# A change to a kernel

A Trainium2 kernel in Tile. Each change is traced through the code before it is run; then its result is given, and at the end why.

## The inputs

From the reference program:

~~~python
D_MODEL = 2048
BATCH = 1
SEQ = 256
DEPTH = 1
N_MIXERS = 2
N_META = 16
CONV_WIDTH = 31
HEAD_DIM = 64
N_HEADS = D_MODEL // HEAD_DIM
N_KV_HEADS = N_HEADS // 8
GROUP = N_HEADS // N_KV_HEADS
WINDOW = 128
BLOCK = 128
N_BUCKETS = 32
MAX_DISTANCE = 128
D_FF = ((8 * D_MODEL + 3 * 256 - 1) // (3 * 256)) * 256
QKV_WIDTH = (N_HEADS + 2 * N_KV_HEADS) * HEAD_DIM
RMS_EPS = 1e-6
LN_EPS = 1e-5
NEG_INF = -1e30
CHUNK = 64
CONV_WIDTH_2 = 1024
CONV_K = 3
SGU_WIDTH = 1024
SGU_HEADS = 8
SGU_HEAD_DIM = SGU_WIDTH // SGU_HEADS
SGU_BLOCK = 128
N_BRANCH = 2
IN_COLS = 3 * CONV_WIDTH_2 + 2 * SGU_WIDTH + N_BRANCH * D_MODEL
N_GROUPS = 4
EXPERTS_PER_GROUP = 4
N_EXPERTS = N_GROUPS * EXPERTS_PER_GROUP
TOP_K_INNER = 2
D_EXPERT = D_MODEL // 4
EPS = 1e-6
_drawn_inputs = setup_inputs
def setup_inputs(seed=0):
    out = dict(first_inputs(seed))
    for name, value in second_inputs(seed + 1).items():
        if name != "x":
            out[name + "_2"] = value
    return out
def setup_inputs(seed=0):
    import zlib
    import numpy as np
    out = dict(_drawn_inputs(seed))
    spreads = {}
    factors = {'norm_ffn_post': 3.191,
     'norm_mix_g_2': 3.529,
     'sgu_ln_g_2': 8.0,
     'sgu_ln_b_2': 29.941,
     'sgu_b_s_2': 6.987,
     'norm_ffn_g_2': 4.716,
     'b_router_group_2': 4.571,
     'b_router_expert_2': 64.0,
     'norm_final_g_2': 7.892}
    for name, (base, spread) in spreads.items():
        noise = np.random.default_rng([zlib.crc32(name.encode()), seed]).standard_normal(out[name].shape)
        drawn = base * np.exp(spread * noise) if base else spread * noise
        out[name] = jnp.asarray(drawn.astype(out[name].dtype))
    for name, factor in factors.items():
        out[name] = (out[name] * factor).astype(out[name].dtype)
    return out
~~~

## The kernel

This version passes the check below. Parts that the changes do not touch are left out, as marked.

~~~python
from collections import deque
from contextlib import ExitStack
import concourse.bass as bass
import concourse.tile as tile
from concourse import mybir
F32 = mybir.dt.float32
F32R = mybir.dt.float32r
BF16 = mybir.dt.bfloat16
I32 = mybir.dt.int32
ACT = mybir.ActivationFunctionType
OP = mybir.AluOpType
AX = mybir.AxisListType.X
P = 128
D = 2048
KB = D // P
T = 256
META = 16
N0 = T + META
TAPS = 31
LEFT = TAPS - 1 - META
SHIFT = 48
FB = 44
FH = 24
CB = 8
NE = 16
CAP = 64
OFF = 1000
VECS = [("b_in", 32), ("w_dw", TAPS * KB), ("b_dw", KB), ("ln_g", KB), ("ln_b", KB), ("b_out", KB),
        ("mix_pre", KB), ("mix_post", KB), ("ffn_pre", KB), ("ffn_post", KB), ("mix_2", KB),
        ("ffn_2", KB), ("final", KB), ("conv_w", 24)]
VOFF, NV = {}, 0
for _name, _n in VECS:
    VOFF[_name] = NV
    NV += _n
RAW_BUFS, HI_BUFS, LO_BUFS = 4, 5, 4
FILL_GU, FILL_DOWN, FILL_GATHER = 0.5, 0.5, 0.1
FILL_LAST = 0.3
LEAD, TURN, LATE, ON_PE = 3, 15, 4, 27
PE_TAPS = {k: 1 for k in range(7, 14)}
MOE_HI, MOE_LO = 4, 3
class Stream:
    def __init__(self, nc, raw, parts, order):
        self.nc, self.raw, self.parts, self.order = nc, raw, parts, order
        self.ahead, self.limit = (HI_BUFS, LO_BUFS), 2 * len(order)
        self.loaded = self.n_high = self.n_low = self.pos = 0
        self.raws, self.highs, self.lows = {}, {}, {}
    def load(self, upto):
        while self.loaded < min(upto, len(self.order)):
            t = self.raw.tile([P, 2048], F32, tag="raw", name=f"raw{self.loaded}")
            self.nc.sync.dma_start(out=t, in_=self.order[self.loaded][0])
            self.raws[self.loaded] = t
            self.loaded += 1
    def source(self, half):
        i, s = divmod(half, 2)
        self.load(i + 1)
        return self.raws[i][:, s * 1024 : (s + 1) * 1024]
    def high_to(self, halves):
        while self.n_high < halves:
            hi = self.parts.tile([P, 1024], F32R, tag="hi", bufs=HI_BUFS, name=f"hi{self.n_high}")
            self.nc.scalar.copy(hi, self.source(self.n_high))
            self.highs[self.n_high] = hi
            self.n_high += 1
    def low_to(self, halves):
        while self.n_low < halves:
            i, s = divmod(self.n_low, 2)
            eng = self.nc.gpsimd if self.order[i][1] else self.nc.vector
            lo = self.parts.tile([P, 1024], F32R, tag="lo", bufs=LO_BUFS, name=f"lo{self.n_low}")
            eng.tensor_tensor(lo, self.source(self.n_low), self.highs[self.n_low].bitcast(F32), OP.subtract)
            self.lows[self.n_low] = lo
            self.n_low += 1
            if s == 1:
                del self.raws[i]
                self.load(i + 1 + RAW_BUFS)
    def split_to(self, half, back=0):
        self.high_to(min(half + self.ahead[0] - back, self.limit))
        self.low_to(min(half + self.ahead[1] - back, self.limit))
    def take(self, half, back=0):
        self.split_to(half, back)
        return self.highs.pop(half), self.lows.pop(half)
    def half(self):
        self.pos += 1
        return self.take(self.pos - 1)
    def two_halves(self):
        self.pos += 2
        return [self.take(self.pos - 2 + n, n) for n in range(2)]
class Later:
    def __init__(self):
        self.waiting, self.begun = deque(), []
    def add(self, gen, mark=None):
        self.waiting.append((gen, mark))
    def step(self, begin=True):
        if self.waiting and begin:
            self.begun.append(self.waiting.popleft())
        self.begun = [x for x in self.begun if next(x[0], StopIteration) is not StopIteration]
    def drain(self):
        while self.waiting or self.begun:
            self.step()
    def clear(self, mark):
        while any(m == mark for _, m in (*self.waiting, *self.begun)):
            self.step()
def network(ctx, tc, a, out):
    nc = tc.nc
    ctx.enter_context(tc.manual_schedule())
    pool = lambda name, bufs=1, c=ctx, **kw: c.enter_context(tc.tile_pool(name=name, bufs=bufs, reuse_waits="tile", **kw))
    psum = pool("psum", space=bass.MemoryType.PSUM)
    bank = [psum.tile([P, 512], F32, name=f"bank{i}") for i in range(8)]
    const = pool("const")
    raw = pool("raw", RAW_BUFS)
    parts = pool("parts")
    tmp = pool("tmp", 2)
    tw = pool("tw", 5)
    later = Later()
    order = []
    for j in range(0, KB, 2):
        seq = [(j, 0), (j, 1), (j + 1, 0), (j + 1, 1)]
        order += [(a["cw_in"][jj, c], True) for jj, c in seq]
    order += [(a["cw_out"][g, c], g == 0 and c < 2) for g in range(2) for c in range(8)]
    for f0, f1 in ((0, FH), (FH, FB)):
        order += [(a["gu"][g, c], False) for g in range(f0 // 4, f1 // 4) for c in range(8)]
# ... lines 120 to 130 left out
    def mm(o, l, r, start, stop):
        nc.tensor.matmul(o, l, r, start=start, stop=stop, skip_group_check=True)
    def turn(o, x, n=P):
        nc.tensor.transpose(o, x, idt[:n, :n])
    def three(o, w, x, first, last):
        (wh, wl), (xh, xl) = w, x
        mm(o, wh, xh, first, False)
        mm(o, wh, xl, False, False)
        mm(o, wl, xh, False, last)
    x0 = const.tile([P, KB, N0], F32, name="x0")
    vec = const.tile([P, NV], F32, name="vec")
# ... lines 142 to 147 left out
    V = lambda name, i: vec[:, VOFF[name] + i : VOFF[name] + i + 1]
    ones = const.tile([P, P], F32, name="ones")
    nc.vector.memset(ones, 1.0 / D)
    eps6, eps5 = const.tile([P, 1], F32, name="eps6"), const.tile([P, 1], F32, name="eps5")
    nc.vector.memset(eps6, 1e-6)
    nc.vector.memset(eps5, 1e-5)
    const.tile([P, SHIFT - 8], F32, name="shift")
    aH = const.tile([P, KB, N0], F32R, name="aH")
    aL = const.tile([P, KB, N0], F32R, name="aL")
    y = const.tile([P, KB, T], F32, name="y")
    acc = const.tile([P, 2, T], F32, name="acc")
    rb = const.tile([P, T], F32, name="rb")
    xH, xL = ([t[:].rearrange("p a t -> p (a t)")[:, k * T : (k + 1) * T] for k in range(KB)] for t in (aH, aL))
    xs = list(zip(xH, xL))
    def two_parts(hi, lo, x):
        nc.scalar.copy(hi, x)
        nc.vector.tensor_tensor(lo, x, hi.bitcast(F32), OP.subtract)
    def rsqrt(r, v, eps):
        nc.scalar.activation(r, v, ACT.Sqrt, bias=eps)
        nc.vector.reciprocal(r, r)
    def to_all(r, o):
        for th in range(2):
            mm(o[:, th * P : (th + 1) * P], r[:, th : th + 1].to_broadcast([P, P]), idt, th == 0, True)
# ... lines 171 to 174 left out
    for k in range(0, KB, 2):
        sq, more = (tA.tile([P, N0], F32, tag=f"sq0{n}", bufs=3, name=f"sq0_{k + n}") for n in range(2))
# ... lines 177 to 183 left out
    r0 = wA.tile([P, N0], F32, name="r0")
# ... lines 185 to 187 left out
    ramp = const.tile([P, P], F32, name="ramp")
    nc.gpsimd.iota(ramp, pattern=[[1, P]], base=0, channel_multiplier=-1, allow_small_or_imprecise_dtypes=True)
    glu = [wA.tile([P, LEFT + N0], F32, name=f"glu{i}") for i in range(3)]
    for g in glu:
        nc.gpsimd.memset(g[:, :LEFT], 0.0)
    def normed(k):
        u = tA.tile([P, N0], F32, tag="u0", bufs=3, name=f"u0_{k}")
        nc.vector.scalar_tensor_tensor(u, x0[:, k, :], V("mix_pre", k), r0, OP.mult, OP.mult)
        yield
        nc.scalar.copy(aH[:, k, :], u)
        yield
        nc.vector.tensor_tensor(aL[:, k, :], u, aH[:, k, :].bitcast(F32), OP.subtract)
    dw = y
    accs = wA.tile([P, T], F32, name="accs")
    cen = wA.tile([P, T], F32, name="cen")
    idt = const.tile([P, P], F32, name="idt")
    const.tile([P, 88], F32, name="level")
    on_pe = range(TAPS - ON_PE, TAPS)
    diag = wA.tile([P, len(on_pe), P], F32, name="diag")
    neg = wA.tile([P, P], F32, name="neg")
    ahead = Later()
    for k in range(KB):
        ahead.add(normed(k))
    def conv_in(j, c):
        pa, pg = bank[2 * (j % 2)][:, :N0], bank[2 * (j % 2) + 1][:, :N0]
        for s in range(2):
            hi, lo = stream.half()
            for kk in range(4):
                k = c * 8 + s * 4 + kk
                if j == 0:
                    ahead.step()
                for n, o in enumerate((pa, pg)):
                    sl = slice((2 * kk + n) * P, (2 * kk + n + 1) * P)
                    three(o, (hi[:, sl], lo[:, sl]), (aH[:, k, :], aL[:, k, :]), k == 0, k == KB - 1)
    def gated(j):
        pa, pg = bank[2 * (j % 2)][:, :N0], bank[2 * (j % 2) + 1][:, :N0]
        sg = tA.tile([P, N0], F32, tag="sg", name=f"sg{j}")
        nc.scalar.activation(sg, pg, ACT.Sigmoid, bias=V("b_in", KB + j))
        nc.vector.scalar_tensor_tensor(glu[j % 3][:, LEFT:], pa, V("b_in", j), sg, OP.add, OP.mult)
    early = [wA.tile([P, T], F32, name=f"early{n}") for n in range(2)]
    def tap(j, t):
        end = TAPS - PE_TAPS.get(j, 0)
        ta, gl = bank[4 + j % 2][:, :T], glu[j % 3][:, t : t + T]
        nc.vector.scalar_tensor_tensor(dw[:, j, :] if t == end - 1 else ta, gl, V("w_dw", j * TAPS + t), early[j % 2] if t == 1 else ta, OP.mult, OP.add)
    def taps(j, upto):
        p, gl = early[j % 2], glu[j % 3]
        nc.scalar.activation(p, gl[:, :T], ACT.Identity, scale=V("w_dw", j * TAPS), bias=V("b_dw", j))
        one = deque((j, t) for t in range(1, upto))
        two = deque((j - 1, t) for t in range(TURN, TAPS - PE_TAPS.get(j - 1, 0)) if j)
        for _ in range(min(LEAD, len(two))):
            tap(*two.popleft())
        while one or two:
            for x in (one, two):
                if x:
                    tap(*x.popleft())
    def taps_on_pe(j):
        o = bank[6][:, T:]
        for i, t in enumerate(range(TAPS - PE_TAPS[j], TAPS)):
            mm(o, diags[j][:, i, :], glu[j % 3][:, t : t + T], i == 0, False)
        mm(o, neg, cen, False, True)
        moved[j] = tA.tile([P, T], F32, tag="moved", name=f"moved{j}")
        nc.scalar.copy(moved[j], o)
    def diag_of(j):
        diags[j] = tA.tile([P, max(PE_TAPS.values()), P], F32, tag="diag", name=f"diag{j}")
        for i, t in enumerate(range(TAPS - PE_TAPS[j], TAPS)):
            nc.scalar.activation(diags[j][:, i, :], idt, ACT.Copy, scale=V("w_dw", j * TAPS + t))
    diags, moved = {}, {}
    HEAD = 4
    pc = bank[6][:, :T]
    means, squares = bank[7][:, 4:8], bank[7][:, :4]
    def token_sums(o, t, first, last):
        for th in range(2):
            mm(o[:, 2 * th : 2 * th + 2], t[:, th * P : (th + 1) * P], ones[:, :2], first and th == 0, last)
    def summed(k, eng):
        if k == HEAD:
            eng.tensor_copy(accs, dw[:, k, :])
        else:
            eng.tensor_tensor(accs, accs, dw[:, k, :], OP.add)
        sq = tA.tile([P, T], F32, tag="sq", name=f"sq{k}")
        nc.scalar.activation(sq, dw[:, k, :], ACT.Square)
        return sq
    def conv_stats(k):
        if k < 0:
            return []
        if k < HEAD:
            if k:
                nc.gpsimd.tensor_tensor(cen, cen if k > 1 else dw[:, 0, :], dw[:, k, :], OP.add)
            return []
        if k == HEAD:
            mm(pc, ones, cen, True, True)
            nc.scalar.activation(cen, pc, ACT.Copy, scale=float(KB / HEAD))
        return centred(k)
    def centred(b):
        nc.gpsimd.tensor_tensor(dw[:, b, :], dw[:, b, :], moved.pop(b, cen), OP.add if b in PE_TAPS else OP.subtract)
        return [(b, summed(b, nc.gpsimd))]
    def add_squares(got):
        for b, sq in got:
            token_sums(squares, sq, b == HEAD, False)
    for _ in range(4):
        ahead.step()
    for j in range(2):
        for c in range(2):
            conv_in(j, c)
        gated(j)
        taps(j, TURN)
    nc.vector.tensor_scalar(idt, ramp, 0.0, None, OP.is_equal)
    nc.vector.tensor_scalar(neg, idt, -1.0, None, OP.mult)
    got, got_head = [], []
    for j in range(2, KB):
# ... lines 297 to 307 left out
        if j >= KB - 5:
            for i, t in enumerate(on_pe):
                if i % 4 == j - (KB - 5):
                    nc.scalar.activation(diag[:, i, :], idt, ACT.Copy, scale=V("w_dw", (KB - 1) * TAPS + t))
        if j < KB - 1:
            taps(j, TURN if j < KB - 2 else LATE)
# ... lines 314 to 318 left out
    while any(rests):
        for r in rests:
            if r:
                j, n, t = r.popleft()
                o, start = sums[j, n], (j, n, t) in ((jb, 1, LATE + 1), (jl, 0, 1))
                nc.vector.scalar_tensor_tensor(o if r or n else dw[:, j, :], glu[j % 3][:, t : t + T], V("w_dw", j * TAPS + t),
                                               (cen if n else early[j % 2]) if start else o, OP.mult, OP.subtract if n and start else OP.add)
    nc.vector.tensor_tensor(dw[:, jb, :], dw[:, jb, :], sums[jb, 1], OP.add)
    last = bank[0][:, :T]
    for i, t in enumerate(on_pe):
        mm(last, diag[:, i, :], glu[jl % 3][:, t : t + T], i == 0, False)
        if i == 8:
            add_squares(got)
            got = conv_stats(KB - 3)
    mm(last, neg, cen, False, True)
    add_squares(got)
    token_sums(means, accs, False, False)
    nc.vector.tensor_tensor(dw[:, jl, :], dw[:, jl, :], last, OP.add)
    for k in (jb, jl):
        sq = tA.tile([P, T], F32, tag="sq", name=f"sq{k}")
# ... lines 339 to 341 left out
    mn, d2, rs = (wA.tile([P, 2], F32, name=n) for n in ("mn", "d2", "rs"))
    mean, rstd = bank[2][:, :T], bank[3][:, :T]
    nc.vector.tensor_copy(mn, means[:, ::2])
    nc.vector.tensor_tensor(d2, mn, mn, OP.mult)
    nc.vector.tensor_tensor(d2, squares[:, ::2], d2, OP.subtract)
    nc.scalar.activation(rs, d2, ACT.Sqrt, bias=eps5)
    to_all(mn, mean)
    over = lambda k: nc.vector.tensor_tensor(dw[:, k, :], dw[:, k, :], mean, OP.subtract)
    over(0)
    nc.vector.reciprocal(rs, rs)
    to_all(rs, rstd)
    nc.scalar.preload_act_table(ACT.Silu)
    def ln_silu(k):
        u = tA.tile([P, T], F32, tag="u1", bufs=3, name=f"u1_{k}")
        if k:
            over(k)
        nc.vector.tensor_tensor(u, dw[:, k, :], rstd, OP.mult)
        yield
        nc.scalar.activation(u, u, ACT.Silu, bias=V("ln_b", k), scale=V("ln_g", k))
        nc.scalar.copy(xH[k], u)
        yield
        nc.vector.tensor_tensor(xL[k], u, xH[k].bitcast(F32), OP.subtract)
    side = [1]
    def region(s, i):
        return bank[4 * s + i // 2][:, (i % 2) * T : (i % 2 + 1) * T]
    AHEAD = 3
    def take_side():
        s = side[0]
        side[0] ^= 1
        later.clear(s)
        return s
    def next_half():
        for x in (later, ahead):
            x.step()
        got = stream.half()
        for x in (later, ahead):
            x.step(False)
        return got
    def eight(n_chunks, operand, evac, width=1, pre=None, at=None, eager=False, between=None):
        s = take_side()
        done = lambda u: later.add(evac(u, *[region(s, u * width + n) for n in range(width)]), s)
        if pre is not None:
            for k in range(2 * n_chunks):
                ahead.add(pre(k))
            for k in range(2 * AHEAD):
                ahead.step(k % 2 == 0)
        for c in range(n_chunks):
            if c == n_chunks - 3:
                later.drain()
            if pre is not None and c == n_chunks - 1:
                ahead.drain()
            if c < n_chunks - 1:
                for n in range(2):
                    hi, lo = next_half()
                    if c or pre is None:
                        for i in range(8):
                            sl = slice(i * P, (i + 1) * P)
                            three(region(s, i), (hi[:, sl], lo[:, sl]), operand(2 * c + n, i), c == 0 and n == 0 and i % 2 == 0, False)
                        continue
                    for x in range(2):
                        for i in range(8):
                            sl = slice(i * P, (i + 1) * P)
                            xh, xl = operand(n, i)
                            if x == 0:
                                mm(region(s, i), hi[:, sl], xh, n == 0 and i % 2 == 0, False)
                                mm(region(s, i), lo[:, sl], xh, False, False)
                            else:
                                mm(region(s, i), hi[:, sl], xl, False, False)
            else:
                w = stream.two_halves()
                for begin in (True, False) * 2:
                    later.step(begin)
                for i in range(8):
                    for n, (hi, lo) in enumerate(w):
                        sl = slice(i * P, (i + 1) * P)
                        three(region(s, i), (hi[:, sl], lo[:, sl]), operand(2 * c + n, i), False, n == 1)
                    if eager and i % 2:
                        for u in range((i - 1) // width, i // width + 1):
                            done(u)
                            later.step()
                        if between is not None:
                            between(i)
            if at is not None:
                at(c, s)
        if not eager:
            for u in range(8 // width):
                done(u)
    plain = lambda k, i: xs[k]
    def stage(f):
        f()
        return
        yield
    lone = [const.tile([P, T], F32, name=f"lone{n}") for n in range(2)]
    count = [0]
    def square_to(o):
        if o % 8 == 0:
            return acc[:, o // 8, :]
        if o >= KB - 2:
            return lone[o - KB + 2]
        count[0] += 1
        return tmp.tile([P, T], F32, tag="sq", name=f"sq_{count[0]}")
    def add_square(sq, o, gpsimd=False):
        if o % 8 and o < KB - 2:
            n = o // 8
            (nc.gpsimd if n or gpsimd else nc.vector).tensor_tensor(acc[:, n, :], acc[:, n, :], sq, OP.add)
    def h_squares(k):
        yield
        if k == 0:
            nc.scalar.activation(acc, h[:, k : k + 2, :], ACT.Square)
            return
        count[0] += 1
        sq = tmp.tile([P, 2, T], F32, tag="sq2", bufs=1, name=f"sqb_{count[0]}")
        nc.scalar.activation(sq, h[:, k : k + 2, :], ACT.Square)
        yield
        nc.vector.tensor_tensor(acc, acc, sq, OP.add)
    def total(ps, halves):
        for n in range(halves):
            mm(ps, ones, acc[:, n, :], n == 0, n == halves - 1)
    def residual(gain, r, nxt):
        def pre(k):
            t = tw.tile([P, T], F32, tag="t", name=f"res{gain}{k}")
            nc.vector.scalar_tensor_tensor(t, y[:, k, :], V(gain, k), r, OP.mult, OP.mult)
            nc.vector.tensor_tensor(h[:, k, :], h[:, k, :], t, OP.add)
            yield
            nc.scalar.activation(xH[k], h[:, k, :], ACT.Copy, scale=V(nxt, k))
            yield
            nc.vector.scalar_tensor_tensor(xL[k], h[:, k, :], V(nxt, k), xH[k].bitcast(F32), OP.mult, OP.subtract)
        return pre
    def natural_sums(o, halves, more=()):
        terms = [acc[:, n, :] for n in range(halves)] + list(more)
        for n, t in enumerate(terms):
            for th in range(2):
                mm(o[:, 2 * th : 2 * th + 2], t[:, th * P : (th + 1) * P], ones[:, :2], th == 0 and n == 0, n == len(terms) - 1)
    def evac_co(g):
        def f(u, ps):
            o = g * 8 + u
            nc.vector.tensor_scalar(y[:, o, :], ps, V("b_out", o), None, OP.add)
            yield
            sq = square_to(o)
            nc.scalar.activation(sq, y[:, o, :], ACT.Square)
            yield
            add_square(sq, o)
        return f
    for g in range(2):
        eight(8, plain, evac_co(g), pre=ln_silu if g == 0 else None, eager=g == 1)
        if g == 0:
            nc.scalar.preload_act_table(ACT.Sqrt)
    later.drain()
    rp, rn = (const.tile([P, 2], F32, name=n) for n in ("rp", "rn"))
    o = bank[4 * (side[0] ^ 1)]
    natural_sums(o[:, T:], 2, lone)
    rsqrt(rp, o[:, T : T + 4 : 2], eps6)
    to_all(rp, o[:, :T])
    to_ffn = residual("mix_post", o[:, :T], "ffn_pre")
    ctxA.close()
    ctxC = ctx.enter_context(ExitStack())
    wC = pool("wC", c=ctxC)
    wC.tile([P, SHIFT], F32, name="shiftC")
    hidH = wC.tile([P, FH, T], F32R, name="hidH")
    hidL = wC.tile([P, FH, T], F32R, name="hidL")
    rf = wC.tile([P, T], F32, name="rf")
    rfs = wC.tile([P, 2], F32, name="rfs")
    parked = [wC.tile([P, T], F32, name=f"parked{n}") for n in range(2)]
    def ffn_stat(s):
        yield
        for n in range(2):
            nc.scalar.copy(parked[n], region(s, n))
        yield
        o = bank[4 * s]
# ... lines 511 to 517 left out
        to_all(rn, o[:, :T])
        nc.scalar.copy(rf, o[:, :T])
    for part, (f0, f1) in enumerate(((0, FH), (FH, FB))):
        for g in range(f0 // 4, f1 // 4):
            def evac_gu(u, pg, pu, g=g, f0=f0):
                f = g * 4 - f0 + u
                if g == 0 and u == 0:
                    pg, pu = parked
                t = tw.tile([P, T], F32, tag="t", name=f"gt{g}_{u}")
# ... lines 527 to 531 left out
                yield
                nc.scalar.copy(hidH[:, f, :], t)
                yield
                nc.vector.tensor_tensor(hidL[:, f, :], t, hidH[:, f, :].bitcast(F32), OP.subtract)
            if g == 0:
                def mark_h(c, s):
                    if c == 7:
                        for k in range(0, KB, 2):
                            later.add(h_squares(k))
                        later.add(ffn_stat(s))
                        later.add(stage(lambda: None))
                eight(8, plain, evac_gu, 2, pre=to_ffn, at=mark_h)
            else:
                eight(8, plain, evac_gu, 2)
        for g in range(2):
            def evac_dn(u, ps, g=g, part=part):
                o = g * 8 + u
                if part == 0:
                    yield
                    nc.scalar.copy(y[:, o, :], ps)
                    return
                nc.vector.tensor_tensor(y[:, o, :], ps, y[:, o, :], OP.add)
                yield
                sq = square_to(o)
                nc.scalar.activation(sq, y[:, o, :], ACT.Square)
                yield
                add_square(sq, o)
            eight((f1 - f0) // 2, lambda k, i: (hidH[:, k, :], hidL[:, k, :]), evac_dn, eager=part == 1 and g == 1)
            if part == 1 and g == 0:
                nc.scalar.preload_act_table(ACT.Sqrt)
    later.drain()
    o = bank[4 * (side[0] ^ 1)]
    natural_sums(o[:, T:], 2, lone)
    nc.vector.tensor_tensor(rp, o[:, T : T + 4 : 2], rfs, OP.add)
    nc.scalar.activation(rp, rp, ACT.Sqrt)
    nc.vector.reciprocal(rp, rp)
    to_all(rp, o[:, :T])
    to_proj = residual("ffn_post", o[:, :T], "mix_2")
    ctxC.close()
    ctxD = ctx.enter_context(ExitStack())
    wD = pool("wD", c=ctxD)
    wD.tile([P, SHIFT], F32, name="shiftD")
    yH = wD.tile([P, 2 * CB, T], F32R, name="yH")
    yL = wD.tile([P, 2 * CB, T], F32R, name="yL")
    y2 = wD.tile([P, KB, T], F32, name="y2")
    flat = lambda t, i, n: t[:, i : i + n, :].rearrange("p a t -> p (a t)")
    lng, lnb, convz, zu = flat(y, 0, 4), flat(y, 4, 4), y[:, 8:16, :], y2[:, 0:8, :]
    vn = flat(y2, 8, 8).rearrange("p (h c) -> p h c", h=2)
    sig = lambda o: (y if o < KB else y2)[:, o % KB, :]
    r2 = wD.tile([P, T], F32, name="r2")
    r2s = wD.tile([P, T], F32, name="r2s")
    wsT = wD.tile([P, 8, P], F32, name="wsT")
    bsb = wD.tile([P, 8, P], F32, name="bsb")
    row = lambda ap, n: bass.AP(tensor=ap.tensor, offset=ap.offset, ap=[[0, P], [1, n]])
    nc.gpsimd.dma_start(out=bsb.rearrange("p h i -> p (h i)"), in_=row(a["sgu_bs"], 1024))
    nc.gpsimd.dma_start(out=wsT, in_=a["wsT"])
    nc.gpsimd.memset(wsT[64:, :, :64], 0.0)
    zp = [wD.tile([P, T + 2], F32, name=f"zp{i}") for i in range(2)]
    for z in zp:
        nc.gpsimd.memset(z[:, :2], 0.0)
    wr = const.tile([P, KB, 20], F32, name="wr")
    br = const.tile([P, 20], F32, name="br")
    nc.gpsimd.dma_start(out=wr, in_=a["wr"])
    nc.gpsimd.dma_start(out=br, in_=row(a["br"], 20))
    for k in range(KB):
        nc.gpsimd.tensor_tensor(wr[:, k, :], wr[:, k, :], V("ffn_2", k).to_broadcast([P, 20]), OP.mult)
    before, onesb = const.tile([P, P], BF16, name="before"), const.tile([P, P], BF16, name="onesb")
    fold = const.tile([P, P], F32, name="fold")
    slot_row, slot_col = const.tile([P, CAP], F32, name="slot_row"), const.tile([P, 1], F32, name="slot_col")
    falling = const.tile([P, 4], F32, name="falling")
    iota = lambda t, pattern, base, up: nc.gpsimd.iota(t, pattern=pattern, base=base, channel_multiplier=up, allow_small_or_imprecise_dtypes=True)
    nc.gpsimd.memset(onesb, 1.0)
    nc.gpsimd.memset(fold, 0.0)
    iota(slot_row, [[1, CAP]], -OFF, 0)
    iota(falling, [[-1, 4]], 4, 0)
    for half in (slice(0, 64), slice(64, P)):
        iota(slot_col[half, :], [[0, 1]], -OFF, 1)
    s = take_side()
    for k in range(KB):
        ahead.add(to_proj(k))
    for k in range(2 * AHEAD):
        ahead.step(k % 2 == 0)
    for c in range(8):
        for n in range(2):
            hi, lo = next_half()
            k = 2 * c + n
            for th in range(2):
                sl = slice(th * P, (th + 1) * P)
                for w, x in ((hi, xH), (hi, xL), (lo, xH)):
                    for q in range(2):
                        mm(bank[4 * s + 2 * th + q], x[k][:, sl], w[:, q * 512 : (q + 1) * 512], k == 0 and w is hi and x is xH, k == KB - 1 and w is lo)
    nc.gpsimd.dma_start(out=lng, in_=row(a["sgu_g"], 1024))
    nc.gpsimd.dma_start(out=lnb, in_=row(a["sgu_b"], 1024))
    def proj_stat():
        yield
        nc.scalar.copy(vn[:, 0, :512], bank[4 * s])
        yield
        o = bank[4 * s]
# ... lines 630 to 635 left out
        to_all(rn, o[:, :T])
        nc.scalar.copy(r2, o[:, :T])
        yield
        nc.gpsimd.tensor_tensor(r2s, r2, r2, OP.mult)
    st6, mv = wD.tile([P, 2, 2, 6], F32, name="st6"), wD.tile([P, 2, 2], F32, name="mv")
    sd = wD.tile([P, 2], F32, name="sd")
    def v_norm():
        for th in range(2):
            yield
            for q in range(2):
                to = vn[:, th, q * 512 : (q + 1) * 512]
                nc.scalar.activation(to, bank[4 * s + 2 * th + q] if th or q else to, ACT.Gelu_apprx_tanh, scale=rn[:, th : th + 1])
            yield
            for q in range(2):
                nc.vector.bn_stats(st6[:, th, q, :], vn[:, th, q * 512 : (q + 1) * 512])
            nc.vector.bn_aggr(mv[:, th, :], st6[:, th])
        yield
        nc.scalar.activation(sd, mv[:, :, 1], ACT.Sqrt, bias=eps6)
        nc.scalar.preload_act_table(ACT.Gelu_apprx_tanh)
        yield
        nc.vector.reciprocal(sd, sd)
        for th in range(2):
            nc.vector.tensor_scalar(vn[:, th, :], vn[:, th, :], mv[:, th, 0:1], sd[:, th : th + 1], OP.subtract, OP.mult)
            yield
            yield
        for t, op in ((lng, OP.mult), (lnb, OP.add)):
            for th in range(2):
                nc.vector.tensor_tensor(vn[:, th, :], vn[:, th, :], t, op)
                yield
                yield
    for k in range(0, KB, 2):
        later.add(h_squares(k))
    later.add(proj_stat())
    later.add(v_norm(), s)
    for g in range(2):
        def evac_ch(u, pc_, ph, g=g):
            j = g * 4 + u
            t = tw.tile([P, T], F32, tag="t", name=f"ct{j}")
            nc.vector.tensor_tensor(t, pc_, r2s, OP.mult)
            z, o = zp[j % 2], convz[:, j, :]
            nc.vector.tensor_tensor(z[:, 2:], ph, t, OP.mult)
            yield
            yield
            nc.vector.tensor_scalar(o, z[:, :T], V("conv_w", j * 3), None, OP.mult)
            for t in (1, 2):
                nc.vector.scalar_tensor_tensor(o, z[:, t : t + T], V("conv_w", j * 3 + t), o, OP.mult, OP.add)
        eight(8, plain, evac_ch, 2)
    def evac_b(i, ps):
        t = tw.tile([P, T], F32, tag="t", name=f"bt{i}")
        nc.vector.tensor_tensor(t, ps, convz[:, i, :], OP.mult)
        nc.vector.tensor_tensor(t, t, r2, OP.mult)
        yield
        nc.scalar.copy(yH[:, i, :], t)
        yield
        nc.vector.tensor_tensor(yL[:, i, :], t, yH[:, i, :].bitcast(F32), OP.subtract)
    eight(8, plain, evac_b)
    nc.vector.tensor_scalar(before, ramp, 0.0, None, OP.is_gt)
    for half in (slice(0, 64), slice(64, P)):
        nc.vector.tensor_copy(fold[half, :64], idt[half, half])
    def evac_u(i, ps):
        nc.vector.tensor_tensor(zu[:, i, :], ps, r2, OP.mult)
        yield
        nc.scalar.activation(zu[:, i, :], zu[:, i, :], ACT.Gelu_apprx_tanh)
    eight(8, plain, evac_u)
    def mixed(hd, o):
        t = tw.tile([P, T], F32, tag="t", name=f"vm{hd}")
        nc.vector.tensor_tensor(t.rearrange("p (n i) -> p n i", n=2), o.rearrange("p (n i) -> p n i", n=2),
                                bsb[:, hd, None, :].to_broadcast([P, 2, P]), OP.add)
        nc.vector.tensor_tensor(t, t, zu[:, hd, :], OP.mult)
        yield
        nc.scalar.copy(yH[:, CB + hd, :], t)
        yield
        nc.vector.tensor_tensor(yL[:, CB + hd, :], t, yH[:, CB + hd, :].bitcast(F32), OP.subtract)
    for g in range(4):
        def evac_g(i, ps, g=g):
            o = g * 8 + i
            nc.vector.tensor_tensor(sig(o), ps, r2, OP.mult)
            yield
            nc.scalar.activation(sig(o), sig(o), ACT.Sigmoid)
        def mixing(c, s):
            if c == 5:
                for hd in range(8):
                    o = region(s ^ 1, hd)
                    for n in range(2):
                        mm(o[:, n * P : (n + 1) * P], vn[:, n, hd * P : (hd + 1) * P], wsT[:, hd, :], hd % 2 == 0 and n == 0, True)
                    later.add(mixed(hd, o), s ^ 1)
        eight(8, plain, evac_g, at=mixing if g == 0 else None)
    for g in range(4):
        def evac_up(u, p1, p2, g=g):
            o = g * 4 + u
            t, t2 = (tw.tile([P, T], F32, tag="t", name=f"up{o}_{n}") for n in range(2))
            nc.vector.tensor_tensor(t, p1, sig(o), OP.mult)
            nc.vector.tensor_tensor(t2, p2, sig(KB + o), OP.mult)
            nc.vector.tensor_tensor(t, t, t2, OP.add)
            yield
            nc.scalar.copy(xH[o], t)
            yield
            nc.vector.tensor_tensor(xL[o], t, xH[o].bitcast(F32), OP.subtract)
        eight(4, lambda k, i: (yH[:, (i % 2) * CB + k, :], yL[:, (i % 2) * CB + k, :]), evac_up, 2)
    ctxE = ctx.enter_context(ExitStack())
    def evac_o(g):
        def f(u, ps):
            o = g * 8 + u
            nc.vector.tensor_tensor(h[:, o, :], h[:, o, :], ps, OP.add)
            yield
            sq = square_to(o)
            nc.scalar.activation(sq, h[:, o, :], ACT.Square)
            yield
            add_square(sq, o)
            yield
            nc.scalar.activation(y[:, o, :], h[:, o, :], ACT.Copy, scale=V("ffn_2", o))
        return f
    eight(8, plain, evac_o(0))
    nc.scalar.preload_act_table(ACT.Sqrt)
# ... lines 750 to 752 left out
    tH, tL = ([wE.tile([P, 2, 512], F32R, name=f"t{x}{q}") for q in range(4)] for x in "HL")
    small = lambda shape, name: wE.tile([P] + shape, F32, name=name)
    other = [bank[4 * (side[0] ^ 1) + i] for i in range(4)]
    lp = other[0][:20, :T]
    def router(k):
        mm(lp, wr[:, k, :], h[:, k, :], k == 0, k == KB - 1)
    def natural(q, banks):
        todo = []
        for th in range(2):
            o = banks[th]
            for n in range(4):
                turn(o[:, n * P : (n + 1) * P], y[:, 4 * q + n, th * P : (th + 1) * P])
            hi, lo = tH[q][:, th, :], tL[q][:, th, :]
            nc.scalar.copy(hi, o)
            todo.append(lambda hi=hi, lo=lo, o=o: nc.vector.tensor_tensor(lo, o, hi.bitcast(F32), OP.subtract))
        return todo
    def on_the_way(c, s):
        if c >= 4 and c < 7:
            for k in range((c - 4) * 3, min(8, (c - 3) * 3)):
                router(k)
        if c in (3, 4):
            for f in natural(c - 3, other[1:3] if c == 3 else [other[3], other[1]]):
                f()
    def router_behind(i):
        for k in (i + 5, i + 6):
            if 8 <= k:
                router(k)
    eight(8, plain, evac_o(1), at=on_the_way, eager=True, between=router_behind)
    later.drain()
    mine = [bank[4 * (side[0] ^ 1) + i] for i in range(4)]
    pr = mine[0]
    for k in range(14, KB):
        router(k)
    rn3 = small([2], "rn3")
    lt = wE.tile([20, T], F32, name="lt")
    natural_sums(pr, 2, lone)
    nc.scalar.copy(lt, lp)
    nc.scalar.activation(rn3, pr[:, 0:4:2], ACT.Sqrt, bias=eps6)
    nc.scalar.preload_act_table(ACT.Exp)
# ... lines 792 to 800 left out
    low2 = natural(2, [other[2], other[3]])
    low3 = natural(3, mine[2:4])
    rows = lambda t: t.rearrange("p a t e -> p (a t) e")
    bc = lambda t, n: t[:, :, None].to_broadcast([P, n, 4])
    lgr, lge = rows(lg), rows(lg[:, 1:])
    m1, top1, eq1, oh1 = small([10], "m1"), small([10], "top1"), small([10, 4], "eq1"), small([10, 4], "oh1")
    m2, top2, eq2, oh2 = small([8], "m2"), small([8], "top2"), small([8, 4], "eq2"), small([8, 4], "oh2")
    def first_of(x, m, eq, top, oh, n):
        nc.vector.tensor_reduce(m, x, AX, OP.max)
        nc.vector.tensor_tensor(eq, x, bc(m, n), OP.is_equal)
        nc.vector.tensor_tensor(eq, eq, falling[:, None, :].to_broadcast([P, n, 4]), OP.mult)
        nc.vector.tensor_reduce(top, eq, AX, OP.max)
        nc.vector.tensor_tensor(oh, eq, bc(top, n), OP.is_equal)
# ... lines 814 to 816 left out
    nc.vector.scalar_tensor_tensor(rest, oh1[:, 2:], -3.0e38, lge, OP.mult, OP.add)
    nc.vector.tensor_tensor(eg, lg[:, 0], bc(m1[:, :2], 2), OP.subtract)
    nc.scalar.activation(eg, eg, ACT.Exp)
    first_of(rest, m2, eq2, top2, oh2, 8)
    nc.vector.tensor_tensor(e2, m2, m1[:, 2:], OP.subtract)
    nc.scalar.activation(e2, e2, ACT.Exp)
    nc.scalar.preload_act_table(ACT.Silu)
    both = small([8, 4], "both")
    nc.vector.tensor_tensor(both, oh1[:, 2:], oh2, OP.add)
    chosen = lambda th: oh1[:, th, :]
    maskb = wE.tile([P, 2, NE], BF16, name="maskb")
    of_half = lambda t, th: t.rearrange("p (g t) e -> p g t e", t=2)[:, :, th, :]
    for th in range(2):
        nc.vector.tensor_tensor(maskb[:, th, :].rearrange("p (g e) -> p g e", e=4), of_half(both, th), bc(chosen(th), 4), OP.mult)
    pp = pr[:, 384:416]
    mm(pp[:, :NE], before, maskb[:, 0, :], True, True)
    mm(pp[:, NE:], onesb, maskb[:, 0, :], False, False)
    mm(pp[:, NE:], before, maskb[:, 1, :], False, True)
    place = small([2, 2 * NE], "place")
    nc.vector.scalar_tensor_tensor(place[:, :, :NE], maskb, -float(OFF), pp.rearrange("p (t e) -> p t e", t=2), OP.mult, OP.add)
    turn_of = ["first"]
    def one_hot(q):
        t = wF.tile([P, 2, 4, CAP], F32R, tag="hot", name=f"hot{q}_{turn_of[0]}")
        for th in range(2):
            nc.vector.tensor_tensor(t[:, th], place[:, th, 4 * q : 4 * q + 4, None].to_broadcast([P, 4, CAP]),
                                    slot_row[:, None, :].to_broadcast([P, 4, CAP]), OP.is_equal)
        return t
    def X(k):
        return (aH if k < 8 else aL)[:].rearrange("p a t -> p (a t)")[:, (k % 8) * 512 : (k % 8 + 1) * 512]
    def gather(k, hot, o):
        for n, t in enumerate((tH, tL)):
            for th in range(2):
                mm(o[:, n * T : (n + 1) * T], t[k // 4][:, th, k % 4 * P : (k % 4 + 1) * P], hot[:, th].rearrange("p e s -> p (e s)"), n == 0 and th == 0, th == 1)
    def gathered(k, o, eng):
        eng(X(k).rearrange("p (e n s) -> p n e s", n=2, s=CAP), o.rearrange("p (n e s) -> p n e s", n=2, s=CAP))
    hot = one_hot(0)
    placeT = wE.tile([2 * NE, T], F32, name="placeT")
    most, more = small([1], "most"), small([3], "more")
    nmore, nmore_i = small([1], "nmore"), wE.tile([P, 1], I32, name="nmore_i")
    by_half = lambda t: t.rearrange("p (g t) -> p g t", t=2)
    def gates():
        for f in low2 + low3:
            f()
            yield
        to_all(rn3, bank[3][:, :T])
        nc.scalar.copy(rb, bank[3][:, :T])
        yield
        nc.vector.tensor_reduce(pg, eg, AX, OP.add)
        nc.vector.tensor_scalar(w1, e2, 1.0, None, OP.add)
        nc.vector.reciprocal(pg, pg)
        nc.vector.reciprocal(w1, w1)
        yield
        nc.vector.tensor_tensor(by_half(w1), by_half(w1), pg[:, None, :].to_broadcast([P, 4, 2]), OP.mult)
        nc.vector.tensor_tensor(by_half(w1), by_half(w1), oh1[:, :2].rearrange("p t g -> p g t"), OP.mult)
        nc.vector.tensor_tensor(e2, e2, w1, OP.mult)
# ... lines 872 to 882 left out
        pn = bank[3][:, T : T + NE]
        mm(pn, onesb, maskb[:, 0, :], True, False)
        mm(pn, onesb, maskb[:, 1, :], False, True)
        yield
        nc.vector.tensor_reduce(most, pn, AX, OP.max)
# ... lines 888 to 891 left out
    yx = wE.tile([P, 8, T], F32, name="yx")
    Yt = [t.rearrange("p a t -> p (a t)") for t in (y[:, :8, :], y[:, 8:, :], yx)]
    def experts(hot, stream, extra):
# ... lines 895 to 897 left out
        def product(o, x, hi, lo, g, first, last):
            sl = slice(g * 512, (g + 1) * 512)
            mm(o, x, hi[:, sl], first, False)
            mm(o, x, lo[:, sl], False, last)
        def beat():
            got = stream.half()
            for _ in range(len(posts)):
                posts.popleft()()
            if jobs:
                jobs.popleft()()
            return got
        def fill(us):
            credit[0] = min(credit[0] + us, 1.0)
            while todo and credit[0] > 0:
                cost, f = todo.popleft()
                credit[0] -= cost
                f()
        def post(f, b=None):
            done = []
            def once():
                if not done:
                    done.append(1)
                    f()
            posts.append(once)
            if b is not None:
                reads[b] = once
        def spare():
            b = ring[0]
            ring.rotate(-1)
            if b in reads:
                reads.pop(b)()
            return b, bank[b]
        def spread(e):
            b, o = spare()
            for n in range(2):
                mm(o[:, n * T : (n + 1) * T], idt[: 2 * NE, n * NE + e : n * NE + e + 1].to_broadcast([2 * NE, P]), placeT, n == 0, True)
            sc = wF.tile([P, T], F32, tag="sc", bufs=5, name=f"sc{e}_{turn_of[0]}")
            rs = wF.tile([P, 1], F32, tag="rs", name=f"rs{e}_{turn_of[0]}")
            def scale():
                nc.vector.scalar_tensor_tensor(sc, o[:, :T], slot_col, rb, OP.is_equal, OP.mult, accum_out=rs)
                nc.vector.tensor_tensor(sc, o[:, T:], sc, OP.mult)
            post(scale, b)
            scat[e], rsl[e] = sc, rs
        def scatter(k, es):
# ... lines 942 to 945 left out
            def add():
                nc.vector.tensor_tensor(h[:, k, :], h[:, k, :], o[:, :T], OP.add)
                if NE - 1 in es:
                    post(square)
            def square():
                sq = square_to(k)
                nc.scalar.activation(sq, h[:, k, :], ACT.Square)
                post(lambda: add_square(sq, k, True))
            post(add, b)
        def between(e):
            gu = wF.tile([P, 2, 512], F32, tag="gu", bufs=1, name=f"gu{e}_{turn_of[0]}")
            def out_of_bank():
                nc.scalar.activation(gu[:, 0, :], bank[0], ACT.Copy, scale=rsl[e])
                nc.scalar.copy(gu[:, 1, :], bank[1])
            def folded(g):
                for f in range(4):
                    mm(bank[4 + g][:, f * P : (f + 1) * P], gu[:, g, f * P : (f + 1) * P], fold, f == 0, True)
            view = lambda g: bank[4 + g].rearrange("p (f s) -> p f s", f=4)[:, :, :CAP]
            sg = wF.tile([P, 4, CAP], F32, tag="sg", bufs=1, name=f"sg{e}_{turn_of[0]}")
            hd = wF.tile([P, 4, P], F32R, tag="hd", name=f"hd{e}_{turn_of[0]}")
            hids[e] = hd
            def silu():
                nc.scalar.activation(sg, view(0), ACT.Silu)
            def high():
                nc.scalar.copy(hd[:, :, :CAP], sg)
                if e == NE - 1:
                    nc.scalar.preload_act_table(ACT.Sqrt)
# ... lines 973 to 989 left out
                        def out_of_bank(c=c, o=o):
                            nc.scalar.copy(Yt[e % 3][:, c * 512 : (c + 1) * 512], o)
                            es = (e,) if e in (0, NE - 1) else (e - 1, e)
                            if e == NE - 1 or e % 2 == 0:
                                for k in range(4 * c, 4 * c + 4):
                                    todo.append((0.43 * len(es), lambda k=k: scatter(k, es)))
# ... lines 996 to 1063 left out
def kernel(**inputs):
# ... lines 1065 to 1106 left out
    aps = {n: nc.dram_tensor(n, v.shape, F32, kind="ExternalInput").ap() for n, v in arr.items()}
    out = nc.dram_tensor("out", (P, KB, T), F32, kind="ExternalOutput").ap()
# ... lines 1109 to 1114 left out
~~~

## The check

Each version is built for the chip and then run in the instruction-level simulator with its race detector on. The run must end, and the outputs must be finite and agree with the reference within bounds. A version can fail by a data race, a semaphore race, a deadlock, NaN or inf, wrong values, a read of memory that it has not written, or a refusal by the build. The simulator fills memory that was never written with NaN and refuses most reads of bytes that still belong to an earlier tile. Tile gives a tile its slot at its first write; tiles of one tag take their slots in the order in which the code first writes them, while other ready work may be reordered; a deadlock over slots is found when the kernel is built.

## Change 1, to the kernel above

~~~diff
--- before.py
+++ after.py
@@ -19,6 +19,7 @@
 TAPS = 31
 LEFT = TAPS - 1 - META
 SHIFT = 48
+LONE = 3
 FB = 44
 FH = 24
 CB = 8
@@ -370,8 +371,9 @@
         side[0] ^= 1
         later.clear(s)
         return s
+    slow = Later()
     def next_half():
-        for x in (later, ahead):
+        for x in (later, ahead, slow):
             x.step()
         got = stream.half()
         for x in (later, ahead):
@@ -431,17 +433,17 @@
         f()
         return
         yield
-    lone = [const.tile([P, T], F32, name=f"lone{n}") for n in range(2)]
+    lone = [const.tile([P, T], F32, name=f"lone{n}") for n in range(LONE)]
     count = [0]
     def square_to(o):
         if o % 8 == 0:
             return acc[:, o // 8, :]
-        if o >= KB - 2:
-            return lone[o - KB + 2]
+        if o >= KB - LONE:
+            return lone[o - KB + LONE]
         count[0] += 1
         return tmp.tile([P, T], F32, tag="sq", name=f"sq_{count[0]}")
     def add_square(sq, o, gpsimd=False):
-        if o % 8 and o < KB - 2:
+        if o % 8 and o < KB - LONE:
             n = o // 8
             (nc.gpsimd if n or gpsimd else nc.vector).tensor_tensor(acc[:, n, :], acc[:, n, :], sq, OP.add)
     def h_squares(k):
@@ -472,6 +474,9 @@
         for n, t in enumerate(terms):
             for th in range(2):
                 mm(o[:, 2 * th : 2 * th + 2], t[:, th * P : (th + 1) * P], ones[:, :2], th == 0 and n == 0, n == len(terms) - 1)
+    def idle_products(o, n):
+        for _ in range(n):
+            mm(o, idt, idt, True, True)
     def evac_co(g):
         def f(u, ps):
             o = g * 8 + u
@@ -488,10 +493,13 @@
             nc.scalar.preload_act_table(ACT.Sqrt)
     later.drain()
     rp, rn = (const.tile([P, 2], F32, name=n) for n in ("rp", "rn"))
-    o = bank[4 * (side[0] ^ 1)]
+    o, unread = (bank[4 * (side[0] ^ 1) + n] for n in range(2))
+    idle_products(unread[:, :P], 2)
     natural_sums(o[:, T:], 2, lone)
     rsqrt(rp, o[:, T : T + 4 : 2], eps6)
+    idle_products(unread[:, :P], 2)
     to_all(rp, o[:, :T])
+    idle_products(unread[:, :P], 6)
     to_ffn = residual("mix_post", o[:, :T], "ffn_pre")
     ctxA.close()
     ctxC = ctx.enter_context(ExitStack())
@@ -560,12 +568,15 @@
             if part == 1 and g == 0:
                 nc.scalar.preload_act_table(ACT.Sqrt)
     later.drain()
-    o = bank[4 * (side[0] ^ 1)]
+    o, unread = (bank[4 * (side[0] ^ 1) + n] for n in range(2))
+    idle_products(unread[:, :P], 2)
     natural_sums(o[:, T:], 2, lone)
+    idle_products(unread[:, :P], 3)
     nc.vector.tensor_tensor(rp, o[:, T : T + 4 : 2], rfs, OP.add)
     nc.scalar.activation(rp, rp, ACT.Sqrt)
     nc.vector.reciprocal(rp, rp)
     to_all(rp, o[:, :T])
+    idle_products(unread[:, :P], 6)
     to_proj = residual("ffn_post", o[:, :T], "mix_2")
     ctxC.close()
     ctxD = ctx.enter_context(ExitStack())
@@ -649,7 +660,8 @@
             for q in range(2):
                 nc.vector.bn_stats(st6[:, th, q, :], vn[:, th, q * 512 : (q + 1) * 512])
             nc.vector.bn_aggr(mv[:, th, :], st6[:, th])
-        yield
+        slow.add(v_scaled())
+    def v_scaled():
         nc.scalar.activation(sd, mv[:, :, 1], ACT.Sqrt, bias=eps6)
         nc.scalar.preload_act_table(ACT.Gelu_apprx_tanh)
         yield
@@ -657,11 +669,9 @@
         for th in range(2):
             nc.vector.tensor_scalar(vn[:, th, :], vn[:, th, :], mv[:, th, 0:1], sd[:, th : th + 1], OP.subtract, OP.mult)
             yield
-            yield
         for t, op in ((lng, OP.mult), (lnb, OP.add)):
             for th in range(2):
                 nc.vector.tensor_tensor(vn[:, th, :], vn[:, th, :], t, op)
-                yield
                 yield
     for k in range(0, KB, 2):
         later.add(h_squares(k))
@@ -698,14 +708,15 @@
         nc.scalar.activation(zu[:, i, :], zu[:, i, :], ACT.Gelu_apprx_tanh)
     eight(8, plain, evac_u)
     def mixed(hd, o):
-        t = tw.tile([P, T], F32, tag="t", name=f"vm{hd}")
-        nc.vector.tensor_tensor(t.rearrange("p (n i) -> p n i", n=2), o.rearrange("p (n i) -> p n i", n=2),
-                                bsb[:, hd, None, :].to_broadcast([P, 2, P]), OP.add)
-        nc.vector.tensor_tensor(t, t, zu[:, hd, :], OP.mult)
-        yield
-        nc.scalar.copy(yH[:, CB + hd, :], t)
-        yield
-        nc.vector.tensor_tensor(yL[:, CB + hd, :], t, yH[:, CB + hd, :].bitcast(F32), OP.subtract)
+        t = tmp.tile([P, 2, T], F32, tag="sq2", bufs=1, name=f"vm{hd}")
+        both = slice(CB + hd, CB + hd + 2)
+        nc.vector.tensor_tensor(t.rearrange("p h (n i) -> p h n i", n=2), o.rearrange("p (h n i) -> p h n i", h=2, n=2),
+                                bsb[:, hd : hd + 2, None, :].to_broadcast([P, 2, 2, P]), OP.add)
+        nc.vector.tensor_tensor(t, t, zu[:, hd : hd + 2, :], OP.mult)
+        yield
+        nc.scalar.copy(yH[:, both, :], t)
+        yield
+        nc.vector.tensor_tensor(yL[:, both, :], t, yH[:, both, :].bitcast(F32), OP.subtract)
     for g in range(4):
         def evac_g(i, ps, g=g):
             o = g * 8 + i
@@ -713,12 +724,12 @@
             yield
             nc.scalar.activation(sig(o), sig(o), ACT.Sigmoid)
         def mixing(c, s):
-            if c == 5:
-                for hd in range(8):
+            if 1 <= c <= 4:
+                for hd in (2 * c - 2, 2 * c - 1):
                     o = region(s ^ 1, hd)
                     for n in range(2):
                         mm(o[:, n * P : (n + 1) * P], vn[:, n, hd * P : (hd + 1) * P], wsT[:, hd, :], hd % 2 == 0 and n == 0, True)
-                    later.add(mixed(hd, o), s ^ 1)
+                later.add(mixed(hd - 1, bank[4 * (s ^ 1) + c - 1]), s ^ 1)
         eight(8, plain, evac_g, at=mixing if g == 0 else None)
     for g in range(4):
         def evac_up(u, p1, p2, g=g):
@@ -829,6 +840,7 @@
     for th in range(2):
         nc.vector.tensor_tensor(maskb[:, th, :].rearrange("p (g e) -> p g e", e=4), of_half(both, th), bc(chosen(th), 4), OP.mult)
     pp = pr[:, 384:416]
+    idle_products(mine[1][:, :P], 7)
     mm(pp[:, :NE], before, maskb[:, 0, :], True, True)
     mm(pp[:, NE:], onesb, maskb[:, 0, :], False, False)
     mm(pp[:, NE:], before, maskb[:, 1, :], False, True)
@@ -850,6 +862,7 @@
     def gathered(k, o, eng):
         eng(X(k).rearrange("p (e n s) -> p n e s", n=2, s=CAP), o.rearrange("p (n e s) -> p n e s", n=2, s=CAP))
     hot = one_hot(0)
+    idle_products(mine[1][:, :P], 4)
     placeT = wE.tile([2 * NE, T], F32, name="placeT")
     most, more = small([1], "most"), small([3], "more")
     nmore, nmore_i = small([1], "nmore"), wE.tile([P, 1], I32, name="nmore_i")
~~~

### Trace

1. The hunks, in order.
 - `LONE = 3`; `lone` gains a third [P,256] F32 const tile; `square_to` and `add_square` use the threshold KB - LONE = 13.
 - `slow = Later()`, stepped once per `next_half`.
 - `idle_products` adds F32 matmuls into `unread[:, :P]` or `mine[1][:, :P]` at five places after sums and to_all, and two near the router.
 - The tail of `v_norm` moves to `v_scaled`, queued on `slow`, with fewer yields; it touches vn, sd, mv, lng, lnb.
 - `mixed` handles two heads in a [P,2,256] tile of tag "sq2", bufs=1, in place of tag "t" with 5 slots.
 - `mixing` runs at c = 1..4 instead of c = 5, two heads per chunk.

2. Does `lone` leave a square unwritten? For o = 13, 14, 15 `square_to` gives lone[0], lone[1], lone[2]; o = 8 goes to acc first. `add_square` skips all three. `natural_sums(..., lone)` reads acc halves and every lone tile, so each of the 16 squares is counted once in the printed sums. The evacuations are drained before these sums. The final sum is in lines left out, so its use of lone cannot be checked.

3. Space grows by 1024 bytes per partition. With tag padding ignored, const is about 81.4 KB, raw 32768, parts 36864, tmp 4096, tw 5120, and phase D adds yH, yL and y2 at 16384 each, wsT and bsb at 4096 each, r2 and r2s 2048, zp about 2112. That is about 222,000 bytes, above 208 KiB, and the version before the change builds. So the carveout of the Trainium skill's SBUF page is not the limit this build applies, or some printed tile has another lifetime. Lines 142 to 147 and 750 to 752 are left out, so the exact total cannot be formed. No finding.

4. Idle products. `mm(o, idt, idt, True, True)` has F32 SBUF operands and a 128-column output inside one bank. At the first place side[0]^1 is the side of the last eager `eight`, drained just before, and `unread` is its second bank, while the sums use the first. Start flags clear only `unread`'s bits, per the Trainium skill's PSUM page, and its values were evacuated. The next use of that bank opens with a start on the even region. `idt` was written before the main convolution loop, well ahead. The two later calls write mine[1]; sums and router values are in mine[0] and other[0], and low3 uses mine[2:4]. Harmless there.

5. Is `v_scaled` complete before vn is read? `slow` is stepped only in `next_half`. `v_norm` finishes at the latest in the drain at c = 5 of the first evac_ch `eight`. `v_scaled` needs 8 calls of next (7 yields). Chunks 5 and 6 give 4; the second evac_ch `eight` gives 14 more. vn is read in `mixing`, after the evac_b and evac_u calls as well. The vector operations are issued long before the matmuls, and Tile tracks the dependencies. `v_scaled` reads no PSUM bank, so losing mark s costs nothing. Closed by the 14 steps.

6. Is the other side's bank free when `mixing` writes at c = 1? The evac_u `eight` is not eager, so on entry to the evac_g `eight` `later.waiting` holds exactly evac_u 0..7; earlier work was drained at c = 5 of evac_u. Each `next_half` begins one: c = 0 begins 0 and 1, c = 1 begins 2 and 3, c = 2 begins 4 and 5, c = 3 begins 6 and 7. At c = 1 the matmuls write regions 0 and 1, whose multiplies are already issued; at c = 2 regions 2, 3; at c = 3 regions 4, 5; at c = 4 regions 6, 7. The bank read by mixed is `bank[4*(s^1) + c - 1]`, holding heads 2c-2 and 2c-1, and `hd - 1` = 2c-2. Views are [P,2,2,128] on both sides. zu of those heads has had its Gelu in the following `step(False)`. This part is ordered.

7. Now the tile of `mixed`. There are three stages: stage 1 writes t on vector, stage 2 copies from t on scalar, stage 3 subtracts from t on vector. The tag has one slot. Does any stage 1 precede the previous tile's stage 3 in program order?
 - The queue gets mixed0 at the end of c = 1, behind evac_u 4..7; mixed2 at the end of c = 2; mixed4 at c = 3; mixed6 at c = 4.
 - c = 4, first `next_half`: `step()` begins mixed0, stage 1; `step(False)` runs its stage 2.
 - c = 4, second `next_half`: begun = [mixed0, mixed2]; mixed0 runs stage 3 first, then mixed2 stage 1. Then `step(False)` gives mixed2 stage 2. This pair is well ordered.
 - After c = 4, waiting = [mixed4, mixed6], begun = [mixed2].

8. Chunk c = 5 = n_chunks - 3 opens with `later.drain()`, whose loop calls `self.step()` with begin=True every time, with no `step(False)` between.
 - Drain step 1: mixed2 stage 3; mixed4 stage 1, first write of its t.
 - Drain step 2: begun = [mixed4, mixed6]; mixed4 stage 2, then mixed6 stage 1, first write of vm6's t.
 - Drain step 3: mixed4 stage 3, reading vm4's t; mixed6 stage 2.
 So vm6 needs the sole sq2 slot while vm4 has a reader yet to come. The vector add writing vm6 must wait for vm4's release, which depends on the vector subtract of stage 3, and that subtract stands later in the same vector queue under `manual_schedule()`. The Trainium skill's engine page gives the vector queue as strict FIFO. That is a cycle.

9. Could the older users of sq2 show that this overlap is tolerated? `h_squares` has an empty first stage, then write, then add. At consecutive begins, the step that adds for k runs before the write for k+2, because begun is walked in order. Its tile lives across only one step, so one slot suffices even in a drain. `mixed` keeps its tile across two steps, so one slot does not. The former tag "t" with five slots covered the overlap.

10. Ranking. The slot cycle of vm4 and vm6 follows from static Python order and holds on every schedule; a deadlock over slots is found when the kernel is built, before any values are computed. The remaining changes traced clean where printed, with the final use of lone and the space total unseen. The forecast is a deadlock at the second step of the drain in the first gate product.

Verdict before the run: it deadlocks (chance of passing: 4 in 100).

### Result

The version deadlocked.

~~~text
DeadlockException: Deadlock detected!
Tile raw230_14858 (needed by I-14859, InstDMACopy from kernel.py::51) is waiting for a slot of tag 'raw' of pool 'raw' (bufs=4); all of that tag's slots are held by raw226_14579, raw227_14645, raw228_14711, raw229_14779.
Tile vm6_14848 (needed by I-14849, InstTensorTensor from kernel.py::713) is waiting for a slot of tag 'sq2' of pool 'tmp' (bufs=1); all of that tag's slots are held by vm4_14844.
If the tiles on a line above must be live at the same time, raise bufs= for their tag or give some of them another tag.
  line 1122, in kernel: with tile.TileContext(nc) as tc, ExitStack() as ctx:
~~~

## Trying a fix

Step 8 found it: vm6 waits for the only sq2 slot, held by vm4, whose last reader stands later on the vector queue; raw230 waits behind that. The second yield in mixed must go. Raising bufs would also break this cycle but costs 2048 bytes per partition more.

~~~diff
--- before.py
+++ after.py
@@ -716,5 +716,4 @@
         yield
         nc.scalar.copy(yH[:, both, :], t)
-        yield
         nc.vector.tensor_tensor(yL[:, both, :], t, yH[:, both, :].bitcast(F32), OP.subtract)
     for g in range(4):
~~~

Each step begins at most one generator and walks begun in order, so the copy and subtract of one pair now precede the first write of the next, inside drain as well. The sq2 tile then lives across one step, as in h_squares. No space is added. The remaining risk is what the deadlock hid: the use of the extra lone tile in the left-out final sum. It seems modest. Chance of passing: 86 in 100.

The patched version passed the check.

The pass confirms that one `sq2` slot serves `mixed` once copy and subtract share a stage; the patched version was not run on a chip. The patch cures the fault. It gives up the step between the scalar copy and the vector subtract, and keeps the chunk timing. "The second yield in mixed must go" is too strong for the cycle alone: by the try's own next sentence, a second slot would also break the cycle, and no run tested that or whether it fits.

## Why change 1 failed

The rule is Tile's: a tile holds its slot until its last reader, so under `tc.manual_schedule()` with one slot, when that reader is on the same engine's queue as the next tile's first write, it has to be issued before that write. `drain()` begins one generator per step, so with two of `mixed` waiting a one-slot tile may live across one step, not two. Before the change, `mixed` used the five-slot tag "t" and was queued at the end of chunk 5, after that chunk's drain.

On a chip. The build stops while the instructions are being ordered, so no program exists and nothing reaches a chip.

The trace in hindsight. The forecast was right. Steps 7 and 8 decided it, down to the second drain step. Three small counts are off. Step 1: "at five places after sums and to_all"; the diff has six around them, three in each of two blocks, of which two stand before the sums, besides the two near the router. Step 3: "const is about 81.4 KB"; that leaves out the third `lone` tile, and with it the printed const tiles come to 82,396 bytes. Its "zp about 2112" counts each tile of 1032 bytes as padded to 1056, though the step says that padding is ignored. None of these counts touches the finding. The patched version keeps every hunk and drops only one `yield` inside `mixed`, so its pass settles for the check the open doubts about space and the final use of `lone`, and agrees with steps 4 and 5. It also keeps `mixing` at chunks 1 to 4, so the order at c = 1 that step 6 traces was run too. Step 3's clash between its total and the 208 KiB of the SBUF page stays unexplained by the printed lines.

To carry over. When a staged generator gets a tile from a one-slot tag, step the queue by hand through every `drain()`, which begins one generator per step. If two are waiting and the tile lives across two steps, the second's first write precedes the first's last read. In general, under `tc.manual_schedule()`, where each such step begins another generator that takes the same tag and a tile's last reader is on the same engine's queue as the next tile's first write, a tile that lives across n such steps needs n slots, so either fewer steps or more slots breaks the cycle.
